# A change to a kernel

A Trainium2 kernel in raw Bass. Each change is traced through the code before it is run; then its result is given, and at the end why.

## The inputs

From the reference program:

~~~python
D_MODEL = 2048
BATCH = 1
SEQ = 256
DEPTH = 1
D_MIX = D_MODEL
NSA_HEADS = 8
NSA_KV_HEADS = 2
NSA_GROUP = NSA_HEADS // NSA_KV_HEADS
NSA_HEAD_DIM = 128
NSA_WIDTH = NSA_HEADS * NSA_HEAD_DIM
NSA_KV_WIDTH = NSA_KV_HEADS * NSA_HEAD_DIM
CMP_BLOCK = 32
CMP_STRIDE = 16
SLC_BLOCK = 64
SLC_TOP_N = 16
WINDOW = 512
SLC_QBLK = 64
WIN_QBLK = 128
RWKV_WIDTH = D_MIX - NSA_WIDTH
RWKV_HEAD_DIM = 64
RWKV_HEADS = RWKV_WIDTH // RWKV_HEAD_DIM
DECAY_LORA = 64
AAA_LORA = 64
SHIFT_COLS = 3 * RWKV_WIDTH + DECAY_LORA + AAA_LORA
NUM_BUCKETS = 32
MAX_DISTANCE = 1024
NORM_EPS = 1e-6
RWKV_GN_EPS = 64e-5
COL_Q = NSA_WIDTH
COL_KV = 6 * NSA_KV_WIDTH
COL_GATE = 3 * NSA_HEADS
COL_ZA = NSA_WIDTH
COL_ZB = RWKV_WIDTH
IN_COLS = COL_Q + COL_KV + COL_GATE + COL_ZA + SHIFT_COLS + COL_ZB
DEPTH_2 = 2
CHUNK = 64
Q_BLOCK = 128
N_MIXERS = 4
EPS = 1e-6
NEG_INF = -1e30
A_WIDTH = D_MODEL
A_HEADS = 16
A_HEAD_DIM = A_WIDTH // (2 * A_HEADS)
T5_BUCKETS = 32
T5_MAX_DIST = 128
B_HEADS = 4
def setup_inputs(seed=0):
    out = dict(first_inputs(seed))
    for name, value in second_inputs(seed + 1).items():
        if name != "x":
            out[name + "_2"] = value
    return out
def setup_inputs(seed=0):
    import zlib
    import numpy as np
    out = dict(_drawn_inputs(seed))
    spreads = {}
    factors = {'cmp_pos_k': 8.0,
     'rwkv_ln_b': 2.71,
     'a_qk_g_2': 5.78,
     'a_lambda_2': 5.82,
     'a_subln_g_2': 7.053,
     'b_gate_bias_2': 3.388,
     'b_out_g_2': 7.303}
    for name, (base, spread) in spreads.items():
        noise = np.random.default_rng([zlib.crc32(name.encode()), seed]).standard_normal(out[name].shape)
        drawn = base * np.exp(spread * noise) if base else spread * noise
        out[name] = __import__('jax').numpy.asarray(drawn.astype(out[name].dtype))
    for name, factor in factors.items():
        out[name] = (out[name] * factor).astype(out[name].dtype)
    return out
~~~

## The kernel

This version passes the check below. Parts that the changes do not touch are left out, as marked.

~~~python
import math
from contextlib import ExitStack
import numpy as np
import concourse.bass as bass
from concourse import mybir
F32 = mybir.dt.float32
F32R = mybir.dt.float32r
ACT = mybir.ActivationFunctionType
ALU = mybir.AluOpType
AX = mybir.AxisListType.X
P = 128
S = 256
# ... lines 13 to 32 left out
K_ID, K_ONE, K_BLK, K_LOW, K_UP, K_UPI, K_LV1T, K_LV = 0, 128, 256, 384, 512, 640, 768, 896
K_LQ = K_LV + P
LQ_AT, LQ_W = (0, 64, 128, 160, 192), (64, 64, 32, 32, 32)
K_RST = K_LQ + 224
K_RST64 = K_RST + S
K_CM = K_RST64 + S
K_WIN2 = K_CM + NT * NCMP
K_SEL = K_WIN2 + 126
K_END = K_SEL + P
VA_ROWS = [("pre_norm_g", 16), ("rwkv_mu", 25), ("rwkv_w0", 8), ("rwkv_a0", 8), ("rwkv_k_k", 8),
           ("rwkv_k_a", 8), ("rwkv_r_k", 8), ("rwkv_ln_w", 8), ("rwkv_ln_b", 8)]
A_PRE, A_MU, A_W0, A_A0, A_KK, A_KA, A_RK, A_LNW, A_LNB = 0, 16, 41, 49, 57, 65, 73, 81, 89
B_N0, B_N1, B_GB, B_OG, B_SUB, B_QG, B_KG, B_POSK, B_POSV, B_POST, B_END = 0, 16, 32, 40, 44, 45, 46, 47, 79, 111, 127
# ... lines 46 to 52 stand in the diff
        col = j if lv < ODD else j // b * 2 * b + b + j % b
        cols.append((p % 64 // (2 * b) == col // (2 * b)) & (p % 64 // b < col // b))
    t = np.arange(S)
    cols.append(np.broadcast_to(t % CHUNK_R != 0, (P, S)))
    cols.append(np.broadcast_to(t % GLA_CHUNK != 0, (P, S)))
    for tt in range(NT):
        end = np.arange(NCMP) * CMP_STRIDE + CMP_BLOCK - 1
        cols.append((p + tt * P) - end[None, :] >= 0)
    cols.append(np.arange(126)[None, :] == 62 + p // 64)
    cols.append(p % 32 == 2 * (p // 32) + f // 64)
# ... lines 63 to 68 left out
def half_sums(k, pe, n, rows, out, sq, first, last):
    at = K_WIN2 + 62 - 2 * n
    return pe.matmul(out, k.con[:, at:at + rows], sq, start=first, stop=last)
# ... lines 72 to 85 left out
def view(ap, dims):
    return bass.AP(ap.tensor, ap.offset, [list(ap.ap[0])] + [list(d) for d in dims])
def beside(first, second):
    return view(first, [[second.offset - first.offset, 2], list(first.ap[-1])])
def halves(bank):
    return view(bank, [[1, S], [S, 2]])
# ... lines 92 to 105 left out
def sbuf(nc, ctx, name, shape, dt=F32):
    return ctx.enter_context(nc.sbuf_tensor(name, shape, dt))
# ... lines 108 to 128 left out
        kind, at, width = plan[c]
# ... lines 130 to 142 left out
class Gemm:
    def __init__(self, k, weights, plan, places, final, head=0):
# ... lines 145 to 155 left out
        self.starts, at = [], 0
# ... lines 157 to 160 left out
        self.units, self.sums, self.firsts, self.out = [], [], [], []
        for n, c in enumerate(self.chunks):
# ... lines 163 to 173 left out
            elif c["kind"] == "V":
                k.firsts += 1
                k.released += [(k.tok_first, k.firsts), done]
            elif not 2 <= n < head:
# ... lines 178 to 186 left out
    def bank(self, c, u=0):
        return self.k.ps[:, c if 2 <= c < self.head else G_BANK + (self.units[c] + u) % 2, :]
# ... lines 189 to 201 left out
    def hi(self, act, i):
# ... lines 203 to 206 left out
        k.nc.scalar.activation(k.wh[:, p % RING, 0:m], k.raw[:, p % RAW, 0:m], ACT.Copy).then_inc(k.hi_made, 1)
# ... lines 208 to 212 left out
    def piece(self, pe, i):
# ... lines 214 to 220 left out
        elif q == 0:
# ... lines 222 to 224 left out
        if kind == "V":
            for tt in range(NT):
                if q == 0 and tt:
                    self.free(pe, c, tt)
                ts, os = slice(tt * P, tt * P + P), self.bank(c, tt)
# ... lines 230 to 297 left out
        elif i in self.last:
# ... lines 299 to 319 left out
def merged(slots, stages, at, s0=0):
# ... lines 321 to 332 left out
def scaled_evac(k, g, dve, c, u):
# ... lines 334 to 339 left out
    if spec["kind"] == "W":
        dst = spec["dst"][:, u, :]
        g.done(dve, c, u)
        k.nc.vector.tensor_reduce(dst, halves(g.bank(c, u)), AX, ALU.add).then_inc(k.tile_sum, 1)
# ... lines 344 to 349 left out
    k.nc.vector.tensor_tensor(spec["dst"], g.bank(c)[:, 0:nt * S].rearrange("p (j t) -> p j t", j=nt),
                              view(k.rsb[:, 0:1], [[0, nt], [1, S]]), ALU.mult).then_inc(k.evac_d, 1)
# ... lines 352 to 364 left out
def woven(slots, stages, at, s0=0):
# ... lines 366 to 383 left out
class SparseMixer:
# ... lines 385 to 432 left out
    def pe_stages(self, pe):
        k = self.k
        ident = k.con[:, K_ID:K_ID + P]
# ... lines 436 to 442 left out
        def turned(n):
            pe.wait_ge(self.hr, 2)
            pe.transpose(k.ps[:, 4 + n, 256:256 + 2 * NCMP], self.hidt[self.own[n], :],
                         ident[self.own[n], self.own[n]]).then_inc(self.hd, 1)
# ... lines 447 to 547 left out
    def act_stages(self, act):
# ... lines 549 to 557 left out
        def copied(f):
            act.wait_ge(self.tp, f + 1)
            nc.scalar.activation(self.pct[:, 4 * f:4 * f + 4, :].rearrange("p (b h) t -> p b (h t)", b=2),
                                 k.ps[0:NCMP, 4:6, :], ACT.Copy).then_inc(self.te, 1)
# ... lines 562 to 578 left out
        nc.scalar.activation(self.hid[:, 0, :], k.ps[:, 4, 256:256 + 2 * NCMP], ACT.Copy).then_inc(self.hs, 1)
        yield
        act.wait_ge(self.hd, 2)
        nc.scalar.activation(self.hid[:, 1, :], k.ps[:, 5, 256:256 + 2 * NCMP], ACT.Copy).then_inc(self.hs, 1)
# ... lines 583 to 586 left out
        nc.scalar.activation(self.kc, k.ps[:, 4, 0:2 * NCMP], ACT.Copy).then_inc(self.kve, 1)
        act.wait_ge(self.kv, 2)
        nc.scalar.activation(self.vc.rearrange("p g d -> p (g d)"), k.ps[0:NCMP, 5, 0:2 * P],
                             ACT.Copy).then_inc(self.kve, 1)
# ... lines 591 to 605 left out
        for h in range(NSA_H):
# ... lines 607 to 618 left out
            nc.scalar.activation(self.pt[:, h % 2], k.ps[:, 2:4, 0:3 * P], ACT.Copy).then_inc(self.pte, 1)
# ... lines 620 to 624 left out
    def dve_stages(self, dve):
# ... lines 626 to 628 left out
        def before(h):
# ... lines 630 to 632 left out
            nc.vector.scalar_tensor_tensor(out=self.sc[:, h % 3], in0=k.ps[:, 0:2, 0:3 * P], scalar=scale,
                                           in1=view(self.table(h)[:, 0:1], [[0, 2], [1, 3 * P]]),
                                           op0=ALU.mult, op1=ALU.add).then_inc(self.pre, 1)
# ... lines 636 to 659 left out
        for n, (t, row) in enumerate(((T_KC, B_POSK), (T_VC, B_POSV))):
            for g in range(2):
                nc.vector.tensor_tensor(
                    self.cin[:, n, :, g * NCMP:(g + 1) * NCMP],
                    view(k.proj[:, t + g, 0:1], [[1, CMP_BLOCK], [CMP_STRIDE, NCMP]]),
                    view(k.vb[:, row:row + 1], [[1, CMP_BLOCK], [0, NCMP]]), ALU.add).then_inc(self.ci, 1)
# ... lines 666 to 688 left out
        nc.vector.scalar_tensor_tensor(out=flat, in0=k.ps[:, 4, 0:NT * NSA_H * NCMP], scalar=scale,
                                       in1=k.cbias[:].rearrange("p t h i -> p (t h i)"), op0=ALU.mult,
                                       op1=ALU.add).then_inc(self.ls, 1)
# ... lines 692 to 694 left out
        nc.vector.tensor_tensor(pc, pc, view(cst[:, 0, 0:1], [[1, 16], [0, NCMP]]), ALU.subtract).then_inc(self.sb, 1)
# ... lines 696 to 698 left out
        for tt in range(NT):
            at = K_CM + tt * NCMP
            nc.vector.tensor_tensor(pc[:, tt * 8:tt * 8 + 8, :], pc[:, tt * 8:tt * 8 + 8, :],
                                    view(k.con[:, at:at + 1], [[0, 8], [1, NCMP]]), ALU.mult).then_inc(self.mk, 1)
        dve.wait_ge(self.mk, 2)
        nc.vector.tensor_reduce(cst[:, 1, :], pc, AX, ALU.add).then_inc(self.sm, 1)
# ... lines 705 to 714 left out
        nc.vector.tensor_tensor(pc, pc, view(cst[:, 2, 0:1], [[1, 16], [0, NCMP]]), ALU.mult).then_inc(self.pn, 1)
# ... lines 716 to 740 left out
LV = 6
G_PE = tuple(2 + 3 * LV - 1 + 4 - ch for ch in range(2))
G_DVE = tuple(5 + 3 * LV - 1 + 1 - ch for ch in range(2))
N_ACT = LV - 1 + 3
GROUP_GAPS = (3, 2, 3, 9) + (5,) * (2 * LV - 1) + (5, 5, 5)
# ... lines 746 to 767 left out
    at = [end(0) + 14, end(0) + 17, end(0) + 22]
# ... lines 769 to 773 left out
        for after, gap in zip(waits, PREPARE_GAPS[hh]):
# ... lines 775 to 786 left out
def first_layer(k, a, g, xt, following):
    nc = k.nc
    con = k.con
    ident, one, blk = (con[:, c:c + P] for c in (K_ID, K_ONE, K_BLK))
    low, up, upi = (con[:, c:c + P] for c in (K_LOW, K_UP, K_UPI))
# ... lines 792 to 827 left out
    NL, MU, MT, QQ, AK, RB, RK = range(7)
    def tok(t, ch, u, par):
        at = ch * 512 + u * P + 64 * par
# ... lines 831 to 835 left out
    def unit(m, u):
        return m[:, u * P:(u + 1) * P]
    def rep(mask):
        return view(mask, [[0, 4], [1, P]])
    def quad(m):
        return m.rearrange("p (u f) -> p u f", u=4)
    def rows_of(q):
        return slice(64 * q, 64 * q + 64)
    def odd_columns(m, q, lv, pitch, heads):
        b = 2 << lv
        if lv < ODD:
            return view(m[rows_of(q), 64 * q:64 * q + 1], [[pitch, heads], [1, 64]])
        return view(m[rows_of(q), 64 * q + b:64 * q + b + 1], [[pitch, heads], [2 * b, 32 // b], [1, b]])
    def packed(m, q, lv):
        b, w = 2 << lv, LQ_W[lv]
        if lv < ODD:
            return view(m[rows_of(q), 0:1], [[w, 4], [1, w]])
# ... lines 853 to 858 stand in the diff
        return 2 + (3 * lv - 1 if lv else 0)
    def dv_at(lv):
        return 5 + 3 * lv
    def pe_base(hh, ch):
        return hh * sum(G_PE) + ch * G_PE[0]
    def dve_base(hh, ch):
        return hh * sum(G_DVE) + ch * G_DVE[0]
    def bank(par, y):
        return k.ps[:, 2 * par + y, :]
    def side_bank(par):
        return k.ps[:, 4 + par, :]
    at = stage_slots(g)
    late = nsa_slots(at)
    with ExitStack() as ctx:
# ... lines 873 to 877 left out
        idin, gin, con_in, x_in0, x_in1, x_in2, x_in3, neg, l_in = semaphores(
            nc, ctx, "st", "idin gin con x0 x1 x2 x3 neg lora")
# ... lines 880 to 887 left out
        mm_, dv_, ac_, sp_, sd_ = (semaphores(nc, ctx, "rwc", f"{n}0 {n}1") for n in ("mm", "dv", "ac", "sp", "sd"))
# ... lines 889 to 899 left out
        def spread_out(pe, done):
            for u in range(4):
                rows = slice(32 * u, 32 * u + 32)
                mm = pe.matmul(k.ps[:, u, 0:S], con[rows, K_SEL:K_SEL + P], small[rows, :], start=True, stop=True)
# ... lines 904 to 913 left out
        def pe_stages(pe):
# ... lines 915 to 921 left out
            pe.transpose(k.ps[:, 1, 0:81], va, ident[0:81, 0:81])
            pe.transpose(k.ps[:, 2, 0:B_END], vb, ident[0:B_END, 0:B_END]).then_inc(tr2, 1)
# ... lines 924 to 937 left out
        def pe_prepare(pe, hh):
# ... lines 939 to 974 left out
            for n, (s, tt) in enumerate(fills):
# ... lines 976 to 979 left out
                for u in range(4):
                    mm = pe.transpose(k.ps[:, n % 4, u * P:(u + 1) * P],
                                      fill_source(hh, s)[:, u, tt * P:(tt + 1) * P], ident)
# ... lines 983 to 986 left out
        def pe_group(pe, n):
            hh, ch = groups[n]
            cs = slice(ch * P, (ch + 1) * P)
            buf = [[mat(hh, par * 7 + i) for i in range(7)] for par in range(2)]
            d0, a0 = dve_base(hh, ch), N_ACT * n
            def products(banks, lhs, rhs, done):
                for u in range(4):
                    for par in range(2):
                        ps_ = rows_of(par)
# ... lines 996 to 999 left out
            def side_products(i, lhs, rhs):
                for par in range(2):
                    if 3 * n + i:
                        pe.wait_ge(sd_[par], 3 * n + i)
                products(side_bank, lhs, rhs, sp_)
            if ch == 0:
                pe.wait_ge(ev, 6 * hh + 6)
            if n:
                for par in range(2):
                    pe.wait_ge(dv_[par], d0)
                    pe.wait_ge(ac_[par], a0)
            products(lambda par: bank(par, 0), at_(hh), bt(hh), mm_)
            yield
            products(lambda par: bank(par, 1), bt(hh), at_(hh), mm_)
            yield
            side_products(0, pk, pr)
            yield
            for lv in range(LV):
                for par in range(2):
                    b = buf[par]
# ... lines 1020 to 1031 stand in the diff
                    for u in range(4):
                        if lv == LV - 1:
                            m = pe.matmul(bank(par, 0)[0:64, u * 64:(u + 1) * 64], join(b[NL], u),
                                          diagonal(b[MU], u, 1), start=True, stop=True)
# ... lines 1036 to 1042 stand in the diff
                for par in range(2):
                    b = buf[par]
                    pe.wait_ge(dv_[par], d0 + dv_at(lv) + 1)
                    if lv:
# ... lines 1047 to 1059 stand in the diff
                elif lv == 3:
                    side_products(2, bt(hh), pr)
                yield
            for par in range(2):
                pe.wait_ge(dv_[par], d0 + dv_at(LV) - 1)
                pe.wait_ge(sd_[par], 3 * n + 2)
            for u in range(4 * ch):
                for par in range(2):
                    ps_ = rows_of(par)
                    pe.matmul(bank(par, 0)[:, u * 64:(u + 1) * 64], at_(hh)[ps_, u, cs], state[ps_, u, :],
                              start=(u == 0), stop=False, skip_group_check=True)
            for par in range(2):
                for u in range(4):
                    m = pe.matmul(bank(par, 0)[:, u * 64:(u + 1) * 64], unit(buf[par][AK], u), tok(aa, ch, u, par),
                                  start=(ch == 0 and u == 0), stop=True, skip_group_check=True)
                m.then_inc(mm_[par], 1)
            yield
            for par in range(2):
                pe.wait_ge(ac_[par], a0 + LV)
                for u in range(4):
                    m = pe.matmul(bank(par, 1)[:, u * 64:(u + 1) * 64], unit(buf[par][MU], u),
# ... lines 1081 to 1083 left out
            for par in range(2):
                pe.wait_ge(ac_[par], a0 + LV + 1)
                pe.wait_ge(sd_[par], 3 * n + 3)
            if ch == 0:
                for u in range(4):
                    for par in range(2):
                        pe.matmul(bank(par, 0)[rows_of(par), u * 64:(u + 1) * 64], tok(em, 0, u, par),
                                  xu(par)[:, u * 64:(u + 1) * 64], start=True, stop=False)
                    for par in range(2):
                        m = pe.matmul(bank(par, 0)[rows_of(par), u * 64:(u + 1) * 64], tok(ep(hh), 0, u, par),
# ... lines 1094 to 1096 left out
            for u in range(4 * ch):
                for par in range(2):
                    ps_ = rows_of(par)
                    pe.matmul(bank(par, 1)[ps_, u * P:(u + 1) * P], state[ps_, u, :], pr[ps_, u, cs],
                              start=(u == 0), stop=False, skip_group_check=True)
            for u in range(4):
                for par in range(2):
                    pe.matmul(bank(par, 1)[rows_of(par), u * P:(u + 1) * P], xu(par)[:, u * 64:(u + 1) * 64],
                              unit(buf[par][RB], u), start=(ch == 0 and u == 0), stop=False, skip_group_check=True)
                for par in range(2):
                    m = pe.matmul(bank(par, 1)[rows_of(par), u * P:(u + 1) * P], tok(aa, ch, u, par),
                                  unit(buf[par][RK], u), start=False, stop=True, skip_group_check=True)
# ... lines 1109 to 1111 left out
        def pe_finish(pe, hh):
            for par in range(2):
                pe.wait_ge(ac_[par], N_ACT * (2 * hh + 2))
# ... lines 1115 to 1125 left out
        def act_stages(act):
# ... lines 1127 to 1130 left out
            nc.scalar.activation(lora_x, lora_in, ACT.Copy, scale=omu[:, 24:25]).then_inc(f1, 1)
# ... lines 1132 to 1151 left out
        def act_shift(act, hh, n):
            for pair in shift_pairs(hh, n):
                for u, m, c in pair:
# ... lines 1155 to 1158 left out
                    nc.scalar.activation(post(n)[:, u, :], raw(n, hh)[:, u, :], ACT.Copy,
                                         scale=omu[:, t:t + 1]).then_inc(f1, 1)
                yield
        def act_prepare(act, hh):
# ... lines 1163 to 1201 left out
            for u in range(4):
                j = j0 + u
                nc.scalar.activation(bt(hh)[:, u, :], pk[:, u, :], ACT.Copy,
# ... lines 1205 to 1221 left out
            for n, (s, tt) in enumerate(fills):
                act.wait_ge(tq, 6 * hh + n + 1)
                nc.scalar.activation(flat(fill_target(hh, s))[:, tt * 512:tt * 512 + 512], k.ps[:, n % 4, :],
                                     ACT.Copy).then_inc(ev, 1)
                if n == 2:
                    yield
            yield
        def act_group(act, n):
            hh, ch = groups[n]
            m0 = pe_base(hh, ch)
            buf = [[mat(hh, par * 7 + i) for i in range(7)] for par in range(2)]
            for _ in range(3):
                yield
# ... lines 1235 to 1242 stand in the diff
            m1 = m0 + mm_at(LV)
            if n == 0:
                act.wait_ge(k.rows_out, 32)
            for par in range(2):
                act.wait_ge(mm_[par], m1 + 1)
                nc.scalar.activation(xu(par), bank(par, 0)[:, 0:256], ACT.Copy).then_inc(ac_[par], 1)
            yield
            for par in range(2):
                act.wait_ge(mm_[par], m1 + 2)
                nc.scalar.activation(xu(par), bank(par, 1)[:, 0:256], ACT.Copy).then_inc(ac_[par], 1)
            yield
            for par in range(2):
                ps_ = rows_of(par)
                act.wait_ge(mm_[par], m1 + 4 - ch)
                nc.scalar.activation(pv[ps_, :, ch * P:(ch + 1) * P], quad(bank(par, 1)[ps_, :]),
                                     ACT.Copy).then_inc(ac_[par], 1)
# ... lines 1259 to 1268 left out
        def dve_stages(dve):
# ... lines 1270 to 1273 left out
            nc.vector.tensor_scalar(k.omka[:], k.va[:, A_KA:A_KA + 8], -1.0, 1.0, ALU.mult, ALU.add).then_inc(vec, 1)
            nc.vector.tensor_scalar(omu[:], k.va[:, A_MU:A_MU + 25], -1.0, 1.0, ALU.mult, ALU.add).then_inc(vec, 1)
# ... lines 1276 to 1281 left out
            nc.vector.scalar_tensor_tensor(out=lora_x[:, 1:S], in0=lora_in[:, 0:S - 1],
                                           scalar=k.va[:, A_MU + 24:A_MU + 25], in1=lora_x[:, 1:S],
                                           op0=ALU.mult, op1=ALU.add).then_inc(f2, 1)
# ... lines 1285 to 1297 left out
        def dve_shift(dve, hh, n):
            for pair in shift_pairs(hh, n):
                for u, m, _ in pair:
                    dve.wait_ge(f1, m + 1)
                    t = 8 * n + 4 * hh + u
                    nc.vector.scalar_tensor_tensor(out=post(n)[:, u, 1:S], in0=raw(n, hh)[:, u, 0:S - 1],
                                                   scalar=k.va[:, A_MU + t:A_MU + t + 1],
                                                   in1=post(n)[:, u, 1:S], op0=ALU.mult,
                                                   op1=ALU.add).then_inc(f2, 1)
                yield
        def dve_prepare(dve, hh):
# ... lines 1309 to 1321 left out
            for u in range(4):
                nc.vector.tensor_tensor_scan(cum[:, u, :], con[:, K_RST:K_RST + S], at_(hh)[:, u, :], 0.0,
                                             ALU.mult, ALU.add).then_inc(sc_, 1)
            dve.wait_ge(sc_, 4 * hh + 4)
            nc.vector.tensor_copy(mid[:], view(cum[:, 0, 63:64], [[S, 4], [P, 2]])).then_inc(md, 1)
# ... lines 1327 to 1329 left out
            nc.vector.tensor_tensor(c4, c4, view(mid[:, 0, 0:1], [[1, 8], [0, P]]), ALU.subtract).then_inc(ce, 1)
# ... lines 1331 to 1366 left out
            nc.vector.tensor_copy(dec[:], view(ep(hh)[:, 0, P - 1:P], [[S, 4], [P, 2]])).then_inc(x1, 1)
# ... lines 1368 to 1377 left out
        def dve_group(dve, n):
            hh, ch = groups[n]
            buf = [[mat(hh, par * 7 + i) for i in range(7)] for par in range(2)]
            d0, m0 = dve_base(hh, ch), pe_base(hh, ch)
            def side(i, dst, mask):
                for par in range(2):
                    dve.wait_ge(sp_[par], 3 * n + i + 1)
                    nc.vector.tensor_tensor(quad(buf[par][dst]), quad(side_bank(par)), rep(mask),
                                            ALU.mult).then_inc(sd_[par], 1)
            if ch == 0:
                dve.wait_ge(bn, hh + 1)
            for par in range(2):
# ... lines 1390 to 1397 stand in the diff
                dve.wait_ge(mm_[par], m0 + 2)
                nc.vector.tensor_tensor(quad(b[MU]), quad(bank(par, 1)), rep(con[:, K_LV:K_LV + P]),
                                        ALU.mult).then_inc(dv_[par], 1)
# ... lines 1401 to 1407 stand in the diff
            yield
            for lv in range(LV):
                for par in range(2):
                    b = buf[par]
                    dve.wait_ge(mm_[par], m0 + mm_at(lv) + (2 if lv else 1))
                    if lv == LV - 1:
                        nc.vector.tensor_copy(b[QQ][0:64, 0:256], bank(par, 0)[0:64, 0:256]).then_inc(dv_[par], 1)
# ... lines 1415 to 1423 stand in the diff
                    dve.wait_ge(mm_[par], m0 + mm_at(lv) + (3 if lv else 2))
                    if lv == LV - 1:
                        nc.vector.tensor_copy(quad(b[MU])[0:64, :, 64:P],
                                              bank(par, 0)[0:64, 0:256].rearrange("p (u f) -> p u f", u=4)
                                              ).then_inc(dv_[par], 1)
                        continue
                    for q in range(2):
                        to = odd_columns(b[MU], q, lv, P, 4)
                        nc.vector.tensor_tensor(to, packed(bank(par, 0), q, lv), to, ALU.add).then_inc(dv_[par], 1)
                if lv == 1:
                    side(1, AK, up)
                elif lv == 3:
                    side(2, RB, upi)
                yield
            yield
            yield
            if ch == 0:
                for par in range(2):
                    ps_ = rows_of(par)
                    dve.wait_ge(mm_[par], m0 + mm_at(LV) + 3)
                    nc.vector.tensor_tensor(state[ps_, :, :], bank(par, 0)[ps_, 0:256].rearrange("p (u i) -> p u i", u=4),
                                            view(fac[ps_, 0:1], [[1, 4], [0, 64]]), ALU.mult).then_inc(dv_[par], 1)
            yield
        def dve_finish(dve, hh):
            j0 = 4 * hh
            dve.wait_ge(me, hh + 1)
            for q in range(2):
                y = pv[:, 2 * q:2 * q + 2, :]
                nc.vector.scalar_tensor_tensor(out=y, in0=k.ps[:, q, :].rearrange("p (j t) -> p j t", j=2),
                                               scalar=-1.0 / 64, in1=y, op0=ALU.mult, op1=ALU.add).then_inc(ce2, 1)
            yield
            dve.wait_ge(vs, hh + 1)
            nc.vector.tensor_scalar(small, k.ps[:, 2, 0:S], 1.0 / 64, 64e-5, ALU.mult, ALU.add).then_inc(ve, 1)
# ... lines 1457 to 1463 left out
            for u in range(4):
                j = j0 + u
                nc.vector.tensor_scalar(pv[:, u, :], pv[:, u, :], k.va[:, A_LNW + j:A_LNW + j + 1],
                                        k.va[:, A_LNB + j:A_LNB + j + 1], ALU.mult, ALU.add).then_inc(yn, 1)
            yield
        with nc.Block(no_gpsimd_drain=True) as block:
            @block.sync
            def _(sp):
                sp.dma_start(pre, a["pre_norm_g"][0].rearrange("(k p) -> k p", p=P)).then_inc(gin, 16)
                sp.dma_start(con[:, 0:2 * P], a["constants"][:, 0:2 * P]).then_inc(idin, 16)
                for q in range(PIECES):
                    cs = slice(q * 512, q * 512 + 512)
# ... lines 1476 to 1479 left out
                sp.dma_start(con[:, 2 * P:K_END], a["constants"][:, 2 * P:K_END]).then_inc(con_in, 16)
# ... lines 1481 to 1484 left out
                for p0, (h0, n) in zip((32, 0), BIAS_ROWS):
                    sp.dma_start(k.rows_dram[:, h0:h0 + n, :].rearrange("p h j -> h p j"),
                                 view(rows[p0:p0 + n, 0:1], [[0, SKEW], [1, 384]])).then_inc(k.rows_out, 16)
# ... lines 1488 to 1491 left out
            def _(pool):
# ... lines 1493 to 1514 left out
                for hh in range(2):
# ... lines 1516 to 1519 left out
                    for u in range(4):
                        j = j0 + u
                        nc.gpsimd.tensor_scalar(gains[:, u, :], aa[:, u, :], k.va[:, A_KA + j:A_KA + j + 1],
                                                k.omka[:, j:j + 1], ALU.mult, ALU.add).then_inc(ka, 1)
# ... lines 1524 to 1534 left out
                    nc.gpsimd.tensor_tensor(raw(0, hh), pv, bonus(hh), ALU.add).then_inc(k.half_done, 1)
# ... lines 1536 to 1543 left out
            def _(pe):
# ... lines 1545 to 1555 left out
                pe.transpose(k.ps[:, 5, 0:16], pre, ident[0:16, 0:16]).then_inc(tr, 1)
                steps = chained(g.pe(pe), following.pe(pe, 0, PIECES))
                for kt in range(KT):
# ... lines 1559 to 1566 left out
                    for tt in range(NT):
                        mm = pe.transpose(k.ps[:, kt % 6, tt * P:(tt + 1) * P], x[:, tt, kt * P:(kt + 1) * P], ident)
# ... lines 1569 to 1571 left out
            def _(act):
                act.wait_ge(gd, 1)
                nc.scalar.activation(warm, k.va[:, 0:1], ACT.Copy)
                for kt in range(KT):
                    act.wait_ge(tp, kt + 1)
                    nc.scalar.activation(xt[:, kt, 0:S], k.ps[:, kt % 6, 0:S], ACT.Copy,
# ... lines 1578 to 1592 left out
            def _(dve):
# ... lines 1594 to 1606 left out
                nc.vector.tensor_scalar(st[:, 1, :], st[:, 0, :], 1.0 / D, EPS, ALU.mult, ALU.add).then_inc(ms, 1)
# ... lines 1608 to 1610 left out
                for tt in range(NT):
                    m = nc.vector.tensor_scalar(diag[:, tt, :], ident, k.rst[:, tt:tt + 1], None, ALU.mult)
# ... lines 1613 to 1621 left out
def split_high(k, act, tiles, source, done):
    n = tiles.stop - tiles.start
    k.nc.scalar.activation(k.rounded[:, tiles, :], k.proj[:, source:source + n, :], ACT.Copy).then_inc(done, 1)
# ... lines 1625 to 1641 left out
    at = [g.starts[LATE] + 12]
# ... lines 1643 to 1662 left out
def second_layer(k, a, g1, g2, g3, yg, xtok):
    nc = k.nc
    ident = k.con[:, K_ID:K_ID + P]
    one = k.con[:, K_ONE:K_ONE + P]
    xt = k.xt
    last = len(g1.chunks) - 1
    with ExitStack() as ctx:
# ... lines 1670 to 1679 left out
        lv = k.proj[:, T2_G + 15, :]
# ... lines 1681 to 1698 left out
        at = second_slots(g2)
# ... lines 1700 to 1702 left out
        def turned(n):
            return g2.bank(0) if n == 0 else k.ps[:, (0, 2, 3, 0, 1, 4, 0, 1)[n], :]
# ... lines 1705 to 1783 left out
        def act_stages(act):
# ... lines 1785 to 1804 left out
            for i in range(DIFF_H + 1):
                h = i - 1
                yield
                if i:
                    act.wait_ge(tpd, h + 1)
                    nc.scalar.activation(pt, k.ps[:, 2, 0:3 * P], ACT.Copy).then_inc(pte, 1)
# ... lines 1811 to 1843 left out
        def dve_stages(dve):
# ... lines 1845 to 1851 left out
            nc.vector.tensor_reduce(ls[:, 0:2], lp, AX, ALU.add).then_inc(l2, 1)
# ... lines 1853 to 1856 left out
            nc.vector.tensor_scalar(ls[:, 3:4], ls[:, 2:3], lam_init, None, ALU.add).then_inc(l4, 1)
            def roots(f):
# ... lines 1859 to 1861 left out
                nc.vector.tensor_scalar(rnq, k.ps[0:64, f, 0:S], 1.0 / 64, EPS, ALU.mult, ALU.add).then_inc(rnd, 1)
# ... lines 1863 to 1884 left out
            for i in range(DIFF_H + 1):
                h = i - 1
                if i < DIFF_H:
# ... lines 1888 to 1892 left out
                    nc.vector.tensor_tensor(sc[:, i % 2], k.ps[:, 0:2, 0:3 * P],
                                            view(table(i)[:, 0:1], [[0, 2], [1, 3 * P]]), ALU.add).then_inc(pre, 1)
# ... lines 1895 to 1936 left out
        with nc.Block(no_gpsimd_drain=True) as block:
# ... lines 1938 to 1955 left out
            def _(pool):
                for c in range(last):
# ... lines 1958 to 1962 left out
                    nc.gpsimd.tensor_tensor(acc[:, 0], acc[:, 0], sq[:, c % 2], ALU.add).then_inc(acd, 1)
                for n in range(8):
# ... lines 1965 to 1969 left out
                    nc.gpsimd.tensor_tensor(acc[:, 1], acc[:, 1], sq[:, n % 2], ALU.add).then_inc(a2, 1)
                for n in range(2):
                    for u in range(2):
# ... lines 1973 to 1977 left out
                        nc.gpsimd.tensor_copy(chosen[n][rows, :].rearrange("p (a b) -> p a b", a=16),
                                              view(k.con[rows, at0:at0 + 1], [[1, 16], [0, 64]])).then_inc(ch, 1)
# ... lines 1980 to 2032 left out
            def _(dve):
                def evac(c, u):
                    if g1.chunks[c]["kind"] == "W":
                        g1.done(dve, c, u)
                        o = g1.bank(c, u)
                        nc.vector.tensor_reduce(yg[:, 2 * c + u, :], halves(o), AX, ALU.add).then_inc(k.tile_sum, 1)
                drained(g1.dve(dve, evac, PIECES + LEAD, PIECES))
                dve.wait_ge(ssd, 1)
                nc.vector.tensor_scalar(ms[:], k.ps[:, 5, 0:S], 1.0 / D, EPS, ALU.mult, ALU.add).then_inc(msd, 1)
# ... lines 2042 to 2046 left out
                def scaled(n):
                    y2 = yg[:, 2 * n:2 * n + 2, :]
                    nc.vector.tensor_tensor(y2, y2, view(rsy[:, 0:1], [[0, 2], [1, S]]), ALU.mult).then_inc(tm, 1)
# ... lines 2050 to 2057 left out
                for n in range(8):
                    dve.wait_ge(tm, n + 1)
                    dve.wait_ge(tp, n + 1)
                    nc.vector.tensor_tensor(k.xT[:, 2 * n:2 * n + 2, :],
                                            turned(n).rearrange("p (j t) -> p j t", j=2),
                                            yg[:, 2 * n:2 * n + 2, :], ALU.add).then_inc(xd, 1)
# ... lines 2064 to 2120 left out
    one = k.con[:, K_ONE:K_ONE + P]
# ... lines 2122 to 2128 left out
def norm_means(k, dve, summed, ms, mst, done):
    dve.wait_ge(summed, 1)
    k.nc.vector.tensor_scalar(ms[:], k.ps[:, 5, 0:S], 1.0 / D, EPS, ALU.mult, ALU.add)
    k.nc.vector.tensor_scalar(mst[:], k.ps[:, 4, 0:NT], 1.0 / D, EPS, ALU.mult, ALU.add).then_inc(done, 1)
# ... lines 2133 to 2151 left out
    at = [now]
# ... lines 2153 to 2167 left out
def third_layer(k, a, g1, g2, g3):
# ... lines 2169 to 2171 left out
    one = k.con[:, K_ONE:K_ONE + P]
# ... lines 2173 to 2184 left out
    at = third_slots(g2)
    lead = g2.starts[PIECES + 1]
    with ExitStack() as ctx:
# ... lines 2188 to 2259 left out
        def dve_stages(dve):
# ... lines 2261 to 2263 left out
            for j in range(8):
                dve.wait_ge(gz, j // 2 + 1)
                nc.vector.tensor_scalar(z[:, j, :], k.ps[:, j // 2, (j % 2) * S:(j % 2) * S + S],
                                        k.vb[:, B_GB + j:B_GB + j + 1], None, ALU.add).then_inc(zd, 1)
            yield
            yield
            for f, hs in enumerate(halves):
# ... lines 2271 to 2274 left out
                for j in range(4 * f, 4 * f + 4):
                    nc.vector.tensor_tensor_scan(cum[:, j, :], k.con[:, K_RST64:K_RST64 + S], z[:, j, :], 0.0,
                                                 ALU.mult, ALU.add).then_inc(cs_, 1)
                yield
                dve.wait_ge(cs_, 4 * f + 4)
                nc.vector.tensor_copy(tot[:, hs, :], view(cum[:, 4 * f, CH - 1:CH], [[S, 4], [CH, NCH]])).then_inc(td, 1)
# ... lines 2281 to 2286 left out
                for step in range(1, NCH):
                    if step > 1:
                        dve.wait_ge(ls, f * (pairs - NCH) + sum(NCH - i for i in range(1, step)))
                    for b in range(NCH - step):
                        at = first[b] + step
                        nc.vector.tensor_tensor(fac[:, hs, at:at + 1], fac[:, hs, at - 1:at],
                                                tot[:, hs, b + step:b + step + 1], ALU.add).then_inc(ls, 1)
# ... lines 2294 to 2338 left out
            for h in range(H):
# ... lines 2340 to 2343 left out
                nc.vector.tensor_scalar(rr, k.ps[:, 4, 0:S], 1.0 / DV, EPS, ALU.mult, ALU.add).then_inc(mso, 1)
# ... lines 2345 to 2348 left out
                nc.vector.tensor_tensor(k.proj[:, 4 * h:4 * h + 4, :].rearrange("p (b e) t -> p b e t", b=2),
                                        k.ps[:, 2:4, :].rearrange("p b (e t) -> p b e t", e=2),
                                        view(rr[:, 0:1], [[0, 2], [0, 2], [1, S]]), ALU.mult).then_inc(y1, 1)
# ... lines 2352 to 2414 left out
        with nc.Block(no_gpsimd_drain=True) as block:
# ... lines 2416 to 2423 left out
            def _(pool):
                nc.gpsimd.memset(wg, 0.0).then_inc(wz, 1)
                for n in range(8):
# ... lines 2427 to 2431 left out
                    nc.gpsimd.tensor_tensor(acc[:], acc[:], sq[:, n % 2], ALU.add).then_inc(a2, 1)
# ... lines 2433 to 2458 left out
            def _(dve):
# ... lines 2460 to 2466 left out
                def evac(c, u):
                    g1.done(dve, c, u)
                    if g1.chunks[c]["kind"] == "W":
                        xj, o = k.xT[:, 2 * c + u, :], g1.bank(c, u)
                        nc.vector.tensor_tensor(xj, o[:, 0:S], xj, ALU.add).then_inc(hf, 1)
                        dve.wait_ge(hf, g1.sums[c] - g1.sums[0] + u + 1)
                        nc.vector.tensor_tensor(xj, o[:, S:2 * S], xj, ALU.add).then_inc(k.tile_sum, 1)
                    else:
                        x2 = k.xT[:, 2 * c:2 * c + 2, :]
                        nc.vector.tensor_tensor(x2, g1.bank(c).rearrange("p (j t) -> p j t", j=2), x2,
                                                ALU.add).then_inc(k.evac_d, 1)
# ... lines 2478 to 2508 left out
def last_projection(k, g, out):
    nc = k.nc
    ident = k.con[:, K_ID:K_ID + P]
    xtok = k.arena[:, 4096:8192].rearrange("p (t n) -> p t n", t=NT)
    parts, at = [], 0
# ... lines 2514 to 2519 left out
    turns = (1, 3, 5) if len(g.chunks) == 8 else (1, 2, 3)
    stage = k.arena[:, 8192:9216].rearrange("p (b n) -> p b n", b=2)
    with ExitStack() as ctx:
        tp, tc, st0, st1 = semaphores(nc, ctx, "t3", "tp tc st0 st1")
        stored = (st0, st1)
        with nc.Block(no_gpsimd_drain=True) as block:
# ... lines 2526 to 2535 left out
            def _(act):
                def copies(q):
                    for tt in range(NT):
                        n = 2 * q + tt
                        act.wait_ge(tp, n + 1)
                        nc.scalar.activation(xtok[:, tt, q * 512:(q + 1) * 512], k.ps[:, n % 6, :],
                                             ACT.Copy).then_inc(tc, 1)
# ... lines 2543 to 2548 left out
            def _(dve):
                def evac(c, u):
# ... lines 2551 to 2556 left out
                    nc.vector.tensor_tensor(stage[:, n % 2].rearrange("p (t n) -> p t n", n=w),
                                            g.bank(c, u).rearrange("p (t n) -> p t n", n=w),
                                            xtok[:, ts, col:col + w],
                                            ALU.add).then_inc(k.evac_d if u or w == CW else k.tok_first, 1)
# ... lines 2561 to 2585 left out
    row = k.rows_dram.shape[1] * 384
    for p0 in range(0, P, SKEW):
        at = k.rows_dram.offset + h0 * 384 + P - 1 - p0
# ... lines 2589 to 2598 left out
def program(nc, a, out):
# ... lines 2600 to 2603 left out
    with ExitStack() as ctx:
# ... lines 2605 to 2608 left out
        k.con = sbuf(nc, ctx, "con", [P, K_END])
# ... lines 2610 to 2613 left out
        k.ps = ctx.enter_context(nc.psum_tensor("ps", [P, 8, 512], F32))
        k.rows_dram = nc.dram_tensor("bias_rows_dram", [SKEW, NSA_H + DIFF_H, 384], F32, kind="Internal").ap()
        k.rows_out, k.w1_in, k.hi_made, k.lo_made, k.piece_used, k.evac_a, k.evac_d = (
            ctx.enter_context(nc.semaphore(n)) for n in
            ("rows_out", "w1_in", "hi_made", "lo_made", "piece_used", "evac_a", "evac_d"))
        k.tile_sum, k.tok_first, k.tok_half = (
            ctx.enter_context(nc.semaphore(n)) for n in ("tile_sum", "tok_first", "tok_half"))
        k.va_in, k.vb_in, k.tab_in, k.half_done = (
            ctx.enter_context(nc.semaphore(n)) for n in ("va_in", "vb_in", "tab_in", "half_done"))
        k.raw_in = [ctx.enter_context(nc.semaphore(f"raw_in{i}")) for i in range(RAW)]
        k.o1_hi, k.o1_lo, k.o1_yhi, k.o1_ylo, k.o2_hi, k.o2_lo, k.o3_hi, k.o3_lo = (
            ctx.enter_context(nc.semaphore(n)) for n in ("o1_hi", "o1_lo", "o1_yhi", "o1_ylo", "o2_hi", "o2_lo", "o3_hi", "o3_lo"))
# ... lines 2626 to 2630 left out
        def tile_rooms(t0, n, after=None):
# ... lines 2632 to 2677 left out
~~~

## The check

Each version is built for the chip and then run in the instruction-level simulator with its race detector on. The run must end, and the outputs must be finite and agree with the reference within bounds. A version can fail by a data race, a semaphore race, a deadlock, NaN or inf, wrong values, a read of memory that it has not written, or a refusal by the build. The simulator fills memory that was never written with NaN and refuses most reads of bytes that still belong to an earlier tile. The race detector takes semaphore waits and drains, with what follows from them, as order. Queue order serves between TensorE's matmuls and transposes, except in the row-tile case below; on another engine it does not order a compute instruction's write after an earlier compute instruction's read, whatever the distance. It also counts as data races, when nothing orders them, two engines on one PSUM bank and 32-partition quadrant, reads included; two matmuls from different row tiles of one tiling mode into one bank and quadrant; and two Pool instructions in which different Q7 cores both read or both write the same 16 partitions, the cores being counted from each operand's start partition. A wait on an engine's compute instruction covers its earlier compute instructions. Most reads of SBUF or PSUM bytes last written under another tensor's name are refused, padding included.

## Change 1, to the kernel above

~~~diff
--- before.py
+++ after.py
@@ -46,7 +46,7 @@
 def constants():
     p, f = np.arange(P)[:, None], np.arange(P)[None, :]
     cols = [p == f, np.ones((P, P)), p // 64 == f // 64, f < p, p < f, p <= f,
-            (p // 2 == f // 2) & (f < p)]
+            (p % 64 // 2 == f // 2) & (f < p % 64)]
     cols.append((p // 2 == f // 2) & (p < f))
     for lv in range(5):
         b, j = 2 << lv, np.arange(LQ_W[lv])[None, :]
@@ -853,6 +853,9 @@
         return view(m[rows_of(q), 0:1], [[w, 4], [b, 32 // b], [1, b]])
     def diagonal(m, u, q):
         return m[rows_of(q), u * P + 64 * q:u * P + 64 * q + 64]
+    def turned(m, u, q):
+        at = (4 * q + u) * 64
+        return m[0:64, at:at + 64]
     def join(m, u):
         return m[64:P, u * P:u * P + 64]
     def mm_at(lv):
@@ -1020,12 +1023,13 @@
                     pe.wait_ge(dv_[par], d0 + dv_at(lv))
                     if lv == LV - 1:
                         for u in range(4):
-                            m = pe.transpose(bank(par, 1)[0:64, u * P:u * P + 64], unit(b[MU], u)[0:64, 0:64],
-                                             ident[0:64, 0:64])
+                            m = pe.transpose(turned(bank(par, 1), u, 0), diagonal(b[MU], u, 0), ident[0:64, 0:64])
                         m.then_inc(mm_[par], 1)
                     elif lv:
                         for u in range(4):
-                            m = pe.transpose(bank(par, 1)[:, u * P:(u + 1) * P], unit(b[MU], u), ident)
+                            for q in range(2):
+                                m = pe.transpose(turned(bank(par, 1), u, q), diagonal(b[MU], u, q),
+                                                 ident[rows_of(q), rows_of(q)])
                         m.then_inc(mm_[par], 1)
                 for par in range(2):
                     b = buf[par]
@@ -1036,7 +1040,8 @@
                             continue
                         w = LQ_W[lv]
                         for q in range(2):
-                            m = pe.matmul(bank(par, 0)[rows_of(q), u * w:(u + 1) * w], diagonal(b[NL], u, q),
+                            at = (4 * q + u) * w
+                            m = pe.matmul(bank(par, 0)[0:64, at:at + w], diagonal(b[NL], u, q),
                                           odd_columns(unit(b[MU], u), q, lv, P, 1), start=True, stop=True)
                     m.then_inc(mm_[par], 1)
                 yield
@@ -1047,13 +1052,14 @@
                         pe.wait_ge(ac_[par], a0 + lv)
                     for u in range(4):
                         if lv == LV - 1:
-                            m = pe.matmul(bank(par, 0)[0:64, u * 64:(u + 1) * 64], diagonal(b[MT], u, 0),
+                            m = pe.matmul(bank(par, 0)[0:64, u * 64:(u + 1) * 64], turned(b[MT], u, 0),
                                           b[QQ][0:64, u * 64:(u + 1) * 64], start=True, stop=True)
                             continue
                         w = LQ_W[lv]
                         for q in range(2):
-                            m = pe.matmul(bank(par, 0)[rows_of(q), u * w:(u + 1) * w], diagonal(b[MT], u, q),
-                                          b[QQ][rows_of(q), u * w:(u + 1) * w], start=True, stop=True)
+                            at = (4 * q + u) * w
+                            m = pe.matmul(bank(par, 0)[rows_of(q), u * w:(u + 1) * w], turned(b[MT], u, q),
+                                          b[QQ][0:64, at:at + w], start=True, stop=True)
                     m.then_inc(mm_[par], 1)
                 if lv == 1:
                     side_products(1, pk, at_(hh))
@@ -1235,8 +1241,8 @@
             for lv in range(LV):
                 for par in range(2 * (lv > 0)):
                     act.wait_ge(mm_[par], m0 + mm_at(lv) + 1)
-                    half = slice(0, 64 if lv == LV - 1 else P)
-                    nc.scalar.activation(quad(buf[par][MT])[half, :, half], quad(bank(par, 1))[half, :, half],
+                    n_ = 256 if lv == LV - 1 else 512
+                    nc.scalar.activation(buf[par][MT][0:64, 0:n_], bank(par, 1)[0:64, 0:n_],
                                          ACT.Copy).then_inc(ac_[par], 1)
                 yield
                 yield
@@ -1390,8 +1396,11 @@
                 b = buf[par]
                 dve.wait_ge(mm_[par], m0 + 1)
                 nc.vector.tensor_tensor(quad(b[NL]), quad(bank(par, 0)), rep(low), ALU.mult).then_inc(dv_[par], 1)
-                nc.vector.tensor_tensor(quad(b[MT]), quad(bank(par, 0)), rep(con[:, K_LV1T:K_LV1T + P]),
-                                        ALU.mult).then_inc(dv_[par], 1)
+                for q in range(2):
+                    m = nc.vector.tensor_tensor(b[MT][0:64, 256 * q:256 * q + 256].rearrange("p (u f) -> p u f", u=4),
+                                                quad(bank(par, 0))[rows_of(q), :, rows_of(q)],
+                                                view(con[rows_of(q), K_LV1T:K_LV1T + 1], [[0, 4], [1, 64]]), ALU.mult)
+                m.then_inc(dv_[par], 1)
             yield
             for par in range(2):
                 b = buf[par]
@@ -1401,7 +1410,9 @@
             for par in range(2):
                 b = buf[par]
                 dve.wait_ge(dv_[par], d0 + 3)
-                nc.vector.tensor_tensor(quad(b[MT]), quad(b[MT]), rep(ident), ALU.add).then_inc(dv_[par], 1)
+                turns = b[MT][0:64, :].rearrange("p (u f) -> p u f", u=8)
+                nc.vector.tensor_tensor(turns, turns, view(con[0:64, K_ID:K_ID + 1], [[0, 8], [1, 64]]),
+                                        ALU.add).then_inc(dv_[par], 1)
                 nc.vector.tensor_tensor(quad(b[MU]), quad(b[MU]), rep(ident), ALU.add).then_inc(dv_[par], 1)
             yield
             side(0, RK, upi)
@@ -1415,9 +1426,9 @@
                         continue
                     w = LQ_W[lv]
                     mask = con[:, K_LQ + LQ_AT[lv]:K_LQ + LQ_AT[lv] + 1]
-                    nc.vector.tensor_tensor(b[QQ][:, 0:4 * w].rearrange("p (u f) -> p u f", u=4),
-                                            bank(par, 0)[:, 0:4 * w].rearrange("p (u f) -> p u f", u=4),
-                                            view(mask, [[0, 4], [1, w]]), ALU.mult).then_inc(dv_[par], 1)
+                    nc.vector.tensor_tensor(b[QQ][0:64, 0:8 * w].rearrange("p (u f) -> p u f", u=8),
+                                            bank(par, 0)[0:64, 0:8 * w].rearrange("p (u f) -> p u f", u=8),
+                                            view(mask[0:64, :], [[0, 8], [1, w]]), ALU.mult).then_inc(dv_[par], 1)
                 yield
                 for par in range(2):
                     b = buf[par]
~~~

### Trace

1. The hunks, in order.
   - `constants()`: the mask at `K_LV1T` now uses `p % 64`, so its rows 64 to 127 hold their pattern in columns 0 to 63.
   - New helper `turned(m, u, q)`: partitions 0 to 63, columns `(4*q+u)*64` and the 64 after.
   - `pe_group`, transposes: output goes to `turned(bank(par, 1), u, q)`, input is `diagonal(b[MU], u, q)`, 64x64 each.
   - `pe_group`, first product: output moves from `bank(par, 0)[rows_of(q), u*w:...]` to `bank(par, 0)[0:64, (4*q+u)*w:...]`.
   - `pe_group`, second product: lhsT is `turned(b[MT], u, q)`, rhs is `b[QQ][0:64, ...]`, output stays on `rows_of(q)`.
   - `act_group`: copies `bank(par, 1)[0:64, 0:n_]` to `MT[0:64, 0:n_]`, with n_ 512 or 256.
   - `dve_group`: MT is seeded by two 64-partition instructions, the increment on the second; the identity add covers `[0:64, 8x64]`.
   - `dve_group`: QQ evacuation is `[0:64, 0:8*w]`.
   - No semaphore count or wait value changes.

2. Constants and the seed of MT. For q=1 the instruction reads `con[64:128, K_LV1T:K_LV1T+64]`, where the mask is `(p % 64 // 2 == f // 2) & (f < p % 64)`, the wanted diagonal pattern. Its PSUM input is `quad(bank(par, 0))[64:128, :, 64:128]`, shape [64, 4, 64]; output `MT[0:64, 256:512]` viewed as [64, 4, 64]. Shapes agree. One input is in PSUM and one in SBUF, so the two-SBUF-input quadrant hazard does not arise. Both instructions are on VectorE and the q=1 one carries the increment, whose wait covers the q=0 one. `dve.wait_ge(dv_[par], d0 + 3)` thus still orders the identity add after them, with the three-increment bookkeeping unchanged.

3. Identity add. `turns` is [64, 8, 64] = 512 columns; the second operand is `con[0:64, K_ID]` with dims [0,8],[1,64], the 64x64 identity. Every byte of `MT[0:64, 0:512]` was written in step 2. Rows 64 to 127 of MT need no writer, since the new lhsT reads rows 0 to 63 only.

4. Sizes. At lv=0, w = 64 and `at` runs from 0 to (4*1+3)*64 = 448, ending at 512: exactly one 2 KiB bank. At lv=2, w = 32 and the end is 256. The evacuation reads `0:8*w`, 512 and 256, the same ranges. The mask rows 0 to 63 serve both halves because the mask is built on `p % 64`. Transposes at lv=1 fill columns 0 to 511 of bank(par, 1), and the ACT copy reads 512; at lv=5 four transposes fill 0 to 255 and the copy reads 256. No unwritten PSUM is read.

5. First product, engine geometry. At n=0, lv=0, par=0 the queue issues, in order:
   - u=0, q=0: lhsT `diagonal(b[NL], 0, 0)`, SBUF rows 0 to 63; output bank 0, partitions 0 to 63, columns 0 to 63.
   - u=0, q=1: lhsT `diagonal(b[NL], 0, 1)`, SBUF rows 64 to 127, rhs `odd_columns(...)` on the same rows; output bank 0, partitions 0 to 63, columns 256 to 319.
   - u=1, q=0: rows 0 to 63; the same partitions, columns 64 to 127.
   
   The Trainium skill's TensorE page says the tile row follows where lhsT and rhs start in SBUF, and the column where the output starts in PSUM. So the q=0 matmul sits at tile (0, 0) and the q=1 matmul at tile (64, 0), both 64x64.

6. Does queue order close this? The old output was on `rows_of(q)`: tile (0, 0) wrote quadrants 0 and 1, tile (64, 64) wrote quadrants 2 and 3, so the two never met in a quadrant. Now both write quadrants 0 and 1 of bank 0. The PSUM page of the Trainium skill states that different row tiles cannot access the same bank at the same time, that software must synchronise them, and that two such TensorE writes into one bank and quadrant raise `PSUM_COLLISION`. Disjoint columns do not help, as the conflict is by bank and quadrant. The check likewise excepts row tiles from queue order.

7. Is there a wait between them? The last wait before the loop is `pe.wait_ge(dv_[par], d0 + dv_at(lv))`, ahead of all eight matmuls. The loop body is `at = ...` and `pe.matmul(...)` alone; `m.then_inc(mm_[par], 1)` comes after the eighth. Nothing between q=0 and q=1 waits on PE completion. So the pair is unordered, on the first trip and on every u; par=1 repeats it in bank 2, and lv=1 to 4 repeat it with w = 64, 32, 32, 32.

8. Does other code rely on such a pair? `products` sends rows `rows_of(par)` to a bank that depends on par, and the state products with `at_(hh)[ps_, ...]` likewise go to separate banks per par. `spread_out` sends each 32-row tile to its own bank `k.ps[:, u, 0:S]`. The printed neighbours therefore keep row tiles in different banks, which makes the new pair a departure.

9. The transposes. From lv=1 to lv=4, `diagonal(b[MU], u, 0)` and `diagonal(b[MU], u, 1)` alternate from SBUF rows 0 and 64 into partitions 0 to 63 of bank(par, 1). They run as matmuls in transpose mode, with identity `ident[rows_of(q), rows_of(q)]` on matching rows. The same unordered conflict appears, later than lv=0.

10. Second product. lhsT `turned(b[MT], u, q)` and rhs `b[QQ][0:64, at:at+w]` both start at row 0, so both q are in row tile 0; outputs go to column tiles 0 and 64. One row tile only, so queue order holds. The values match: MT's slot (q, u) with QQ's slot (q, u), and `packed(bank(par, 0), q, lv)` still reads `rows_of(q)` at `u*w`. The bank was drained first, by `pe.wait_ge(dv_[par], d0 + dv_at(lv) + 1)`.

11. Last level. `join(b[NL], u)` and `diagonal(b[MU], u, 1)` use rows 64 to 127 alone, into bank(par, 0)[0:64]. The following product uses rows 0 to 63 after the VectorE wait, which orders it. The transposes there use q=0 only. No conflict at lv=5.

12. Weighing. The arithmetic, shapes, masks and counts hold up, and `start=True` on single-shot products loses nothing since none accumulates. The fault met first is the q=0/q=1 pair of the first product at lv=0 of the first group: two row tiles of the 64x64 mode into bank 0, quadrants 0 and 1, with no wait between. It is present on every schedule. The transposes from lv=1 on are a second instance. The forecast is a data race, as a PSUM conflict between row tiles.

Verdict before the run: it fails with a data race (chance of passing: 4 in 100).

### Result

The version failed with a data race.

~~~text
PsumBankConflict: PSUM bank conflict (core 0): PE WRITE(ps) and the earlier PE WRITE(ps) both use PSUM bank 0, partitions 0-31, and nothing orders them: the earlier instruction is PE instruction #862 and engine PE is only synchronized with PE instructions through #817. PSUM collision: two Tensor Engine matmuls from different row tiles (stationary operands at SBUF partitions 0 and 64, tiling mode 64x64) write the same PSUM bank quadrant (partitions 0-63 and 0-63) without ordering. The PE array runs different row tiles of one tiling mode concurrently; on trn2 this is NRT error 1004 (PSUM_COLLISION) at 4 or more fp32 columns per matmul and silently wrong sums at 1-2 columns.
Prior Instruction I-1404 :  PE Matmult wait:S[rwc_dv1]>=5 out=[dt.float32@ps_set:[[4096, 64], [1, 64]]] in=[dt.float32@proj_set+9728:[[16384, 64], [1, 64]], dt.float32@proj_set+9216:[[16384, 64], [1, 64]]] start_tensor_calc=True stop_tensor_calc=True tile_size=(64, 64) tile_position=(0, 0) 
Current Instruction I-1405 :  PE Matmult out=[dt.float32@ps_set+256:[[4096, 64], [1, 64]]] in=[dt.float32@proj_set+1058368:[[16384, 64], [1, 64]], dt.float32@proj_set+1057856:[[16384, 64], [1, 64]]] start_tensor_calc=True stop_tensor_calc=True tile_size=(64, 64) tile_position=(64, 0) 
~~~

## Trying a fix

Steps 5 to 7 found this fault: PE instructions I-1404 and I-1405 are the u=0, q=0 and q=1 first products, tile positions (0, 0) and (64, 0), at `ps_set` and `ps_set+256` of bank 0. Step 9's transposes need the same completion wait between row tiles.

~~~diff
--- before.py
+++ after.py
@@ -889,5 +889,6 @@
         f1, f2, th, ug, sg, sc_, md, ce, exd, e1, kr, s2, ss, nr, rn, nb, kn, ka, bo, bp, bn, x1, tq, ev = semaphores(
             nc, ctx, "rwp", "f1 f2 th ug sg sc md ce ex e1 kr s2 ss nr rn nb kn ka bo bp bn x1 tq ev")
-        mm_, dv_, ac_, sp_, sd_ = (semaphores(nc, ctx, "rwc", f"{n}0 {n}1") for n in ("mm", "dv", "ac", "sp", "sd"))
+        mm_, dv_, ac_, sp_, sd_, tile_ = (semaphores(nc, ctx, "rwc", f"{n}0 {n}1")
+                                          for n in ("mm", "dv", "ac", "sp", "sd", "tl"))
         me, ce2, s3, vs, ve, vr, vb2, yn, sz, zd = semaphores(nc, ctx, "rwo", "me ce2 s3 vs ve vr vb2 yn sz zd")
         groups = [(hh, ch) for hh in range(2) for ch in range(2)]
@@ -1026,12 +1027,21 @@
                             m = pe.transpose(turned(bank(par, 1), u, 0), diagonal(b[MU], u, 0), ident[0:64, 0:64])
                         m.then_inc(mm_[par], 1)
-                    elif lv:
+                    else:
+                        for u in range(4 * (lv > 0)):
+                            pe.transpose(turned(bank(par, 1), u, 0), diagonal(b[MU], u, 0), ident[0:64, 0:64])
+                        w = LQ_W[lv]
                         for u in range(4):
-                            for q in range(2):
-                                m = pe.transpose(turned(bank(par, 1), u, q), diagonal(b[MU], u, q),
-                                                 ident[rows_of(q), rows_of(q)])
-                        m.then_inc(mm_[par], 1)
+                            m = pe.matmul(bank(par, 0)[0:64, u * w:(u + 1) * w], diagonal(b[NL], u, 0),
+                                          odd_columns(unit(b[MU], u), 0, lv, P, 1), start=True, stop=True)
+                        m.then_inc(tile_[par], 1)
                 for par in range(2):
                     b = buf[par]
+                    if lv < LV - 1:
+                        pe.wait_ge(tile_[par], (LV - 1) * n + lv + 1)
+                    if 0 < lv < LV - 1:
+                        for u in range(4):
+                            m = pe.transpose(turned(bank(par, 1), u, 1), diagonal(b[MU], u, 1),
+                                             ident[64:P, 64:P])
+                        m.then_inc(mm_[par], 1)
                     for u in range(4):
                         if lv == LV - 1:
@@ -1040,8 +1050,7 @@
                             continue
                         w = LQ_W[lv]
-                        for q in range(2):
-                            at = (4 * q + u) * w
-                            m = pe.matmul(bank(par, 0)[0:64, at:at + w], diagonal(b[NL], u, q),
-                                          odd_columns(unit(b[MU], u), q, lv, P, 1), start=True, stop=True)
+                        at = (4 + u) * w
+                        m = pe.matmul(bank(par, 0)[0:64, at:at + w], diagonal(b[NL], u, 1),
+                                      odd_columns(unit(b[MU], u), 1, lv, P, 1), start=True, stop=True)
                     m.then_inc(mm_[par], 1)
                 yield
~~~

At levels 0 to 4 all writes from row tile 0 now precede a completion wait, and only then does row tile 64 write the shared banks. Each group adds five to each `tile_` semaphore, matching `(LV - 1) * n + lv + 1`; `mm_` keeps its order and counts. The new risks are the two extra semaphores, whose total and helper are not printed, and a fault later in the run that the early stop hid. The traced values and shapes make a pass likely. Chance of passing: 83 in 100.

The patched version passed the check.

The pass confirms that the conflict between row tiles is gone; the patched version was not run on a chip. The patch cures the fault, giving up any overlap of the two `q` halves that write one bank. From level 1 on, each wait on `tile_[par]` covers the `q` = 0 transposes into `bank(par, 1)` as well as the `q` = 0 products into `bank(par, 0)`, and the transposes' part was not tested alone. "all writes from row tile 0 now precede a completion wait" is false: the second product writes from it later, behind the `dv_` wait.

## Why change 1 failed

The deciding rule is in the check and on the Trainium skill's PSUM page: row tiles of one tiling mode that write one bank and quadrant need synchronisation, and disjoint columns do not help. Before the change the first product wrote `rows_of(q)`, so its two tiles met in no quadrant, and each transpose at levels 1 to 4 took all 128 rows. A chip would be harmed too: the page gives error 1004 at 4 or more fp32 columns, and here there are at least 32.

The trace in hindsight. The forecast before the run was right, and steps 5 to 7 decided it. Step 8's account of `products` rests on a matmul line that is left out. Step 9's second instance, the alternating transposes into `bank(par, 1)`, is not named by the message and was not run to a report; by the same rule it is likely real. The patched version orders both instances. The simulator pass does not settle the chip's behaviour.

To carry over. When a change moves a matmul's or transpose's output in PSUM or the start partition of its operands, recompute its row tile from its stationary operand's start partition, and check that unordered neighbours from different row tiles of one tiling mode do not share a bank and quadrant, whatever their columns.
